# A change to a kernel

A Trainium2 kernel in Tile. Each change is traced through the code before it is run; then its result is given, and at the end why.

## The inputs

From the reference program:

~~~python
D_MODEL = 1024
BATCH = 1
SEQ = 256
DEPTH = 1
MLSTM_HEADS = 4
MLSTM_HEAD_DIM = 256
MLSTM_WIDTH = MLSTM_HEADS * MLSTM_HEAD_DIM
MLSTM_CONV = 4
MLSTM_CHUNK = 64
MOBA_HEADS = 8
MOBA_HEAD_DIM = 128
MOBA_WIDTH = MOBA_HEADS * MOBA_HEAD_DIM
MOBA_BLOCK = 256
MOBA_TOPK = 3
MOBA_Q_CHUNK = 32
NUM_BUCKETS = 32
REL_MAX_DISTANCE = 128
D_FF = 2816
FFN_CONV = 3
ALPHA = (2 * DEPTH) ** 0.25
BETA = (8 * DEPTH) ** -0.25
LN_EPS = 1e-5
SPLIT_SIZES = (MLSTM_WIDTH, MLSTM_WIDTH, MLSTM_WIDTH, MLSTM_WIDTH,
               MLSTM_HEADS, MLSTM_HEADS,
               MOBA_WIDTH, MOBA_WIDTH, MOBA_WIDTH,
               D_MODEL, D_MODEL)
N_IN = 4 * MLSTM_WIDTH + 2 * MLSTM_HEADS + 3 * MOBA_WIDTH + 2 * D_MODEL
MLSTM_V_START = 2 * MLSTM_WIDTH
MLSTM_F_START = 4 * MLSTM_WIDTH + MLSTM_HEADS
MOBA_V_START = 4 * MLSTM_WIDTH + 2 * MLSTM_HEADS + 2 * MOBA_WIDTH
kernel_name = "hybrid_mlstm_moba_convffn_deepnorm"
~~~

The reference program's inputs, by name, type and shape:

~~~text
x: float32 [1, 256, 1024]
w_in: float32 [1, 1024, 9224]
b_in: float32 [1, 9224]
conv_qk: float32 [1, 4, 2048]
mlstm_norm: float32 [1, 1024]
rel_bias: float32 [32, 8]
w_branch_a: float32 [1, 1024, 1024]
w_branch_b: float32 [1, 1024, 1024]
w_out: float32 [1, 1024, 1024]
ln1_g: float32 [1, 1024]
ln1_b: float32 [1, 1024]
w_up: float32 [1, 1024, 5632]
conv_ffn: float32 [1, 3, 5632]
w_down: float32 [1, 2816, 1024]
ln2_g: float32 [1, 1024]
ln2_b: float32 [1, 1024]
~~~

## The kernel

This version passes the check below. Parts that the changes do not touch are left out, as marked.

~~~python
import math
from contextlib import ExitStack
import numpy as np
import concourse.bass as bass
import concourse.tile as tile
from concourse import mybir
from concourse._compat import with_exitstack
F32 = mybir.dt.float32
F32R = mybir.dt.float32r
BF16 = mybir.dt.bfloat16
AF = mybir.ActivationFunctionType
ALU = mybir.AluOpType
PSUM = bass.MemoryType.PSUM
DRAM = bass.MemoryType.DRAM
P = 128
S = 256
D = 1024
KT = D // P
NG = 4
D_FF = 2816
NF = D_FF // P
NB = 32
REL_MAX = 128
ALPHA = 2.0 ** 0.25
EPS = 1e-5
ATT_SCALE = 128.0 ** -0.5
NEG = -1.0e30
LTOE = 384
WCOLS = KT * 264 + 64
V_BQM, V_BKM, V_BQB, V_BKB, V_BVB, V_BGA, V_BGB = 0, 8, 16, 24, 32, 40, 48
V_CQK, V_NORM, V_LN1G, V_LN1B, V_CFF = 56, 120, 128, 136, 144
NV = V_CFF + 3 * 2 * NF
O_QM, O_KM, O_VM, O_O, O_I, O_F = 0, 1024, 2048, 3072, 4096, 4100
O_QB, O_KB, O_VB, O_GA, O_GB = 4104, 5128, 6152, 7176, 8200
def chunk_order():
# ... lines 36 to 44 left out
    order += [("up", 20), ("up", 21), ("dn", 8), ("dn", 9), ("dn", 10)]
    assert sum(k == "up" for k, _ in order) == NF and sum(k == "dn" for k, _ in order) == NF // 2
    return order
def shift(kind, i):
    if kind in ("vm", "vb", "o"):
        return 48
    if kind in ("wa", "wb"):
        return 56
    if kind == "dn":
        return 40
    return 0 if kind == "wo" else 16
class Kernel:
    def __init__(self, ctx, tc, wst, wif, xt, x, vec, rows, bif, rel, ident, onehot, out):
        self.ctx, self.tc, self.nc = ctx, tc, tc.nc
        self.wst, self.wif_d, self.xt_d, self.x_d, self.vec_d = wst, wif, xt, x, vec
        self.rows_d, self.bif_d, self.rel_d = rows, bif, rel
        self.ident_d, self.onehot_d, self.out = ident, onehot, out
        self.order = chunk_order()
        self.raw, self.w, self.extra = {}, {}, {}
        self.evac, self.side_pe, self.side_elem, self.mixed = {}, {}, {}, {}
    def load(self, s):
        if s >= len(self.order):
            return
        t = self.stream.tile([P, 2048], F32, tag="raw", name=f"raw{s}", bufs=3)
        self.nc.sync.dma_start(t, self.wst[s])
        self.raw[s] = t
    def split_into(self, wh, wl, raw):
        self.nc.scalar.copy(wh, raw)
        self.nc.vector.tensor_sub(wl, raw, wh.bitcast(F32))
    def split(self, s):
        for f in self.split_parts(s):
            f()
    def split_parts(self, s):
        if s >= len(self.order) or s in self.w:
            return []
        raw = self.raw.pop(s)
        if s in self.extra:
            wh, wl = self.extra.pop(s)
            a = 8
        else:
            wh = self.stream.tile([P, WCOLS], F32R, tag="wh", name=f"wh{s}", bufs=3)
            wl = self.stream.tile([P, WCOLS], F32R, tag="wl", name=f"wl{s}", bufs=3)
            a = shift(*self.order[s])
        e, z, n, _ = odd(*self.order[s])
        wh, wl = (t[:, a - e:a + 2048 + z] for t in (wh, wl))
        edges = sorted({0, 256 if e else 0, 2048 if self.order[s][0] == "up" and self.order[s][1] >= 6 else 1024, 2048 - n, 2048})
        cuts = [(*(t[:, self.col(s, b):self.col(s, b) + d - b] for t in (wh, wl)), raw[:, b:d])
                for b, d in zip(edges, edges[1:])]
        self.w[s] = (wh, wl)
        return [lambda c=c: self.split_into(*c) for c in cuts]
    def col(self, s, c):
        e, z, n, _ = odd(*self.order[s])
        return c + (e if c >= 256 else 0) + (z if c >= 2048 - n else 0)
    def mm3(self, ps, ah, al, bh, bl, start, stop, first=None):
        mm = self.nc.tensor.matmul
        mm(ps, ah if first is None else first, bh, start=start, stop=False)
        mm(ps, ah, bl, start=False, stop=False)
        mm(ps, al, bh, start=False, stop=stop)
    def mm_feat(self, s, ps, xh, xl, mid=None):
        wh, wl = self.w.pop(s)
        _, _, n, first = odd(*self.order[s])
        ks = list(range(KT))
        for i, j in enumerate((1, 0) if first and n == P else (0, 1)):
            if i and mid:
                mid()
            js = ks[-1:] + ks[:-1] if first and 256 - n <= j * P else ks
            for k in js:
                a = self.col(s, k * 256 + j * P)
                self.mm3(ps[:, j, :], wh[:, a:a + P], wl[:, a:a + P], xh[:, k, :], xl[:, k, :], k == js[0],
                         k == js[-1])
    def mm_tok(self, s, ps, xh, xl, toks=(0, 1), kouter=False, ks=range(KT), first=None):
        todo = [(k, t) for k in ks for t in toks] if kouter else [(k, t) for t in toks for k in ks]
        for k, t in todo:
            c = slice(t * P, (t + 1) * P)
            a = self.col(s, k * 256)
            wh, wl = (w[:, a:a + 256] for w in self.w[s])
            self.mm3(ps[t], xh[:, k, c], xl[:, k, c], wh, wl, k == 0, k == KT - 1,
                     first if (k, t) == todo[0] else None)
    def ps_main(self, name):
        return self.psum.tile([P, 2, 256], F32, tag="mm", name=name, bufs=3)
    def ps_side(self, shape, name):
        return self.psum.tile(shape, F32, tag="sd", name=name, bufs=5)
    def run(self):
        tc, nc, ctx = self.tc, self.nc, self.ctx
        const = ctx.enter_context(tc.tile_pool(name="const", bufs=1))
        self.stream = ctx.enter_context(tc.tile_pool(name="stream", bufs=3))
        self.psum = ctx.enter_context(tc.tile_pool(name="psum", bufs=1, space=PSUM))
        dram = ctx.enter_context(tc.tile_pool(name="dram", bufs=1, space=DRAM))
        self.const = const
        ctx.enter_context(tc.manual_schedule())
        y_cm = tc.tile_pool(name="y", bufs=1, side="right")
        yp = y_cm.__enter__()
        mix_cm = tc.tile_pool(name="mix", bufs=1)
        mp = mix_cm.__enter__()
        self.yp, self.mp = yp, mp
        pre_cm = tc.tile_pool(name="pre", bufs=1)
        self.xp = xp = pre_cm.__enter__()
        warm = xp.tile([P, 512], BF16, name="warm")
        nc.vector.memset(warm, 0.0)
        wps = self.ps_side([P, 512], "warm_ps")
        for i in range(8):
            nc.tensor.matmul(wps, warm[:, :P], warm, start=True, stop=True)
        xraw = xp.tile([P, KT, S], F32, tag="xraw", name="xraw")
        xth = mp.tile([P, KT, S], F32R, name="xth")
        xtl = mp.tile([P, KT, S], F32R, name="xtl")
        self.xth, self.xtl = xth, xtl
        bo = xp.tile([P, D], F32, name="bo")
        self.bvm = mp.tile([P, D], F32, name="bvm")
        bif = xp.tile([P, 8], F32, name="bif")
        ident = const.tile([P, P], F32, name="ident")
        vec = const.tile([P, NV], F32, name="vec")
        rel = xp.tile([NB, 8], F32, name="rel")
        onehot = xp.tile([NB, LTOE], F32, name="onehot")
        self.wif = xp.tile([P, KT, 8], F32, name="wif")
        self.xfirst = mp.tile([P, P + 16], F32R, name="xfirst")[:, 16:]
        sga = yp.tile([P, KT, S], F32, name="sga")
        self.sg = {"ga": sga, "gb": yp.tile([P, KT, S], F32, name="sgb")}
        self.yah = yp.tile([P, KT, S], F32R, name="yah")
        self.yal = yp.tile([P, KT, S], F32R, name="yal")
        self.ybh = yp.tile([P, KT, S], F32R, name="ybh")
        self.ybl = yp.tile([P, KT, S], F32R, name="ybl")
        self.sigo = sigo = mp.tile([P, 2, D], F32, name="sigo")
        self.ident, self.vec = ident, vec
        raw = [self.stream.tile([P, 2048], F32, tag="raw", name=f"raw{s}", bufs=3) for s in range(2)]
        raw += [self.sg["gb"].rearrange("p k s -> p (k s)"), sigo.rearrange("p k s -> p (k s)")]
        whl = [tuple(self.stream.tile([P, WCOLS], F32R, tag=n, name=f"{n}{s}", bufs=3) for n in ("wh", "wl"))
               for s in (0, 2, 3)]
        whl.insert(1, tuple(t.rearrange("p k s -> p (k s)") for t in (self.yah, self.yal)))
        whl[2], whl[3] = (tuple(t[:, 48:48 + KT * 264] for t in whl[s]) for s in (2, 3))
        brow = sga[0:1, :, :].rearrange("p k s -> p (k s)")
        dma = nc.sync.dma_start
        cut = [(k // 4, slice(k % 4 * 512, k % 4 * 512 + 512)) for k in range(KT)]
        pieces = {0: 1, 1: 1, 2: 1, 3: 1, 4: 2, 6: 2}
        for k, (s, c) in enumerate(cut):
            dma(xraw[:, k], self.xt_d[:, k])
            for t in (2, 3, s) if k < 2 else (2, s, 3):
                if t == s:
                    dma(raw[s][:, c], self.wst[s, :, c])
                elif k in pieces:
                    d = slice(k * 256, (k + pieces[k]) * 256)
                    dma(raw[t][:, d], self.wst[t, :, d])
                if t == 3 and k == 0:
                    dma(self.wif, self.wif_d)
            if k == 3:
                dma(brow.rearrange("p (a d) -> p a d", a=2), self.rows_d[0:2, :].unsqueeze(0))
                dma(bif, self.bif_d.to_broadcast([P, 8]))
        nc.gpsimd.partition_broadcast(bo, brow[:, 0:D])
        nc.gpsimd.partition_broadcast(self.bvm, brow[:, D:2 * D])
        for t, d in ((rel, self.rel_d), (onehot, self.onehot_d), (ident, self.ident_d), (vec, self.vec_d)):
            nc.gpsimd.dma_start(t, d)
        v3 = [t.rearrange("p (k f) -> p k f", k=KT) for t in whl[3]]
        for k, (s, c) in enumerate(cut):
            self.split_into(xth[:, k], xtl[:, k], xraw[:, k])
            if k == 0:
                nc.gpsimd.tensor_copy(self.xfirst, xth[:, 0, 0:P])
            n = pieces.get(k, 0)
            d = slice(k * 256, (k + n) * 256)
            if n:
                self.split_into(whl[2][0][:, d], whl[2][1][:, d], raw[2][:, d])
            if k >= 2:
                self.split_into(whl[s][0][:, c], whl[s][1][:, c], raw[s][:, c])
            if k == 0:
                self.split_into(v3[0][:, :, 256:264], v3[1][:, :, 256:264], self.wif)
            if n:
                self.split_into(*(t[:, k:k + n, 0:256] for t in v3),
                                raw[3][:, d].rearrange("p (k f) -> p k f", k=n))
            if k < 2:
                self.split_into(whl[s][0][:, c], whl[s][1][:, c], raw[s][:, c])
        rh, rl = (xp.tile([NB, 8], F32R, name=f"rel{n}") for n in "hl")
        oneh = self.ybl.rearrange("p k s -> p (k s)")[0:NB, 0:LTOE]
        self.split_into(rh, rl, rel)
        nc.scalar.copy(oneh, onehot)
        self.step_o(whl, bo)
        for s in range(4, 9):
            if s == 7:
                self.split(4)
            self.load(s)
        g = nc.gpsimd
        self.hl = {n: (mp.tile([P, 2, S], F32R, name=n + "h"), mp.tile([P, 2, S], F32R, name=n + "l"))
                   for n in ("qm", "km", "kb")}
        self.qb = [mp.tile([P, 2, P], d, name=f"qb{n}") for n, d in (("h", F32R), ("l", F32R), ("f", F32))]
        self.kbf = mp.tile([P, 2, P], F32, name="kbf")
        self.vb = [mp.tile([P, S], d, name=f"vb{n}") for n, d in (("h", F32R), ("l", F32R), ("f", F32))]
        self.vmh = mp.tile([P, 2, 258], F32R, name="vmh")
        self.vml = mp.tile([P, 2, 258], F32R, name="vml")
        g.memset(self.vmh[:, :, 256:258].bitcast(F32), 1.0)
        g.memset(self.vml[:, :, 256:258].bitcast(F32), 0.0)
        self.cbuf = mp.tile([P, 2, S + 3], F32, name="cbuf")
        g.memset(self.cbuf[:, :, 0:3], 0.0)
        self.nM = mp.tile([P, S], F32, name="nM")
        self.nMb = mp.tile([P, S], F32, name="nMb")
        self.toe = mp.tile([P, 2, S], F32, name="toe")
        self.cv = {n: mp.tile([P, 2, S], F32, name="cv" + n) for n in ("qm", "km")}
        self.ones4 = xp.tile([4, 2 * S], F32, name="ones4")
        g.memset(self.ones4[:, 0:S], 1.0)
        g.memset(self.ones4[:, S:2 * S], 0.0)
        self.mhalf = const.tile([P, 2], F32, name="mhalf")
        g.memset(self.mhalf, -0.5)
        N = len(self.order)
        self.start_g = {}
        for s, (kind, i) in enumerate(self.order):
            if kind == "qm":
                self.start_g[i] = s
        self.pst = {}
        self.rel_bias_expand((rh, rl), oneh)
        self.gates_schedule(bif)
        for gi in range(NG):
            self.group_schedule(gi)
        self.bands = [dram.tile([2, P * LTOE], F32, name=f"band{i}") for i in range(NG)]
        self.table = dram.tile([8, LTOE], F32, name="table")
        self.mrows = dram.tile([4, S], F32, name="mrows")
        att_cm = tc.tile_pool(name="att", bufs=1)
        post_cm = tc.tile_pool(name="post", bufs=1)
        mg_cm = tc.tile_pool(name="merged", bufs=1)
        ffn_cm = tc.tile_pool(name="ffn", bufs=1)
        ahead_cm = tc.tile_pool(name="ahead", bufs=1, side="right")
# ... lines 261 to 264 left out
        for s, (kind, i) in list(enumerate(self.order))[4:]:
# ... lines 266 to 268 left out
            if s == first["wa"]:
# ... lines 270 to 274 left out
                self.mgh = mg.tile([P, KT, S], F32R, name="mgh")
                self.mgl = mg.tile([P, KT, S], F32R, name="mgl")
            if s == first["wo"]:
# ... lines 278 to 280 left out
                for j in range(2):
                    self.extra[first["up"] + j] = tuple(
                        zp.tile([P, 2112], F32R, name=f"ahead{n}{j}") for n in "hl")
            if s == first["up"]:
# ... lines 285 to 287 left out
                self.fp.tile([P, 24], F32, name="gap")
            late = s == first["up"]
            self.elem_work(s, [] if late else self.split_parts(s + 2))
            self.load(s + 5)
            if s in (first["wo"], first["wo"] + 1):
# ... lines 293 to 302 left out
    def elem_work(self, s, split=()):
        work = self.evac.pop(s - 1, [])
        work = (list(work) if isinstance(work, (list, tuple)) else [work]) + self.side_elem.pop(s, [])
        work = self.mixed.pop(s, lambda w: w)(work)
        split = list(split)
        for f in work:
            if f is not None:
                f()
            elif split:
                split.pop(0)()
        for f in split:
            f()
    def open_att(self, ap):
        self.ap = ap
        self.pt = [(ap.tile([P, 2, P], F32R, name=f"pth{i}"), ap.tile([P, 2, P], F32R, name=f"ptl{i}"),
                    ap.tile([P, P], F32, name=f"ptf{i}")) for i in range(2)]
    def copy_band(self, g):
        self.nc.gpsimd.dma_start(self.bands[g].rearrange("h (p c) -> h p c", p=P),
                                 self.table[2 * g:2 * g + 2, :].unsqueeze(1).to_broadcast([2, P, LTOE]))
    def load_band(self, g):
        src = self.bands[g][:, 127:127 + P * (LTOE - 1)].rearrange("h (p c) -> p h c", c=LTOE - 1)
        self.nc.gpsimd.dma_start(self.toe, src[:, :, 0:S])
    def step_o(self, whl, bo):
        nc = self.nc
        mm = nc.tensor.matmul
        banks = [[self.ps_side([P, 512], f"ps_o0{t}") for t in "ab"]]
        banks += [[t.rearrange("p a b -> p (a b)")[:, 0:n] for t in (self.ps_main(f"ps_o{c}a"),
# ... lines 330 to 332 left out
        def rows(k):
            a, b = (t[:, k % 4 * 512:k % 4 * 512 + 512] for t in whl[k // 4])
            for i, n in ((1, 256), (2, 264), (0, 0)) if k < 2 else ((1, 256), (0, 0), (2, 264)):
                yield (banks[i], *((t[:, k * n:k * n + n] for t in whl[i + 1]) if i else (a, b)))
        for k in range(KT):
            def go(ps, x, w, start, stop):
                for t in range(2):
                    mm(ps[t], x[:, k, t * P:(t + 1) * P], w, start=start and k == 0, stop=stop and k == KT - 1)
            for ps, wh, wl in rows(k):
                go(ps, self.xth, wh, True, False)
                go(ps, self.xtl, wh, False, False)
                go(ps, self.xth, wl, False, True)
        cols = [slice(0, 512), slice(512, 768), slice(768, D)]
        def add(i, t):
            c = cols[i]
            nc.vector.tensor_add(self.sigo[:, t, c], banks[i][t][:, 0:c.stop - c.start], bo[:, c])
        def sig(i):
            so = self.sigo[:, :, cols[i]]
            nc.scalar.activation(so, so, AF.Sigmoid)
        self.o_sums = [lambda i=i, t=t: add(i, t) for i in (2, 1) for t in range(2)]
        self.evac[3] = [lambda t=t: add(0, t) for t in range(2)] + [None, None]
        self.side_elem.setdefault(5, []).extend([lambda i=i: sig(i) for i in range(3)])
    def step_conv(self, s, n, g):
        nc = self.nc
        ps = self.ps_main(f"ps_{n}{g}")
        self.mm_feat(s, ps, self.xth, self.xtl)
        vb = (V_BQM if n == "qm" else V_BKM) + 2 * g
        ct = (0 if n == "qm" else 8) + 2 * g
        buf, cv = self.cbuf, self.cv[n]
        vec = self.vec
        def tap(t, j):
            c = V_CQK + t * 16 + ct + j
            return vec[:, c:c + 1]
        def taps():
            for j in range(2):
                nc.scalar.activation(buf[:, j, 3:], ps[:, j, :], AF.Identity, bias=vec[:, vb + j:vb + j + 1])
            for j in range(2):
                nc.vector.tensor_scalar(cv[:, j, :], buf[:, j, 3:], tap(3, j), None, op0=ALU.mult)
            for t in (2, 1, 0):
                for j in range(2):
                    nc.vector.scalar_tensor_tensor(cv[:, j, :], buf[:, j, t:t + S], tap(t, j), cv[:, j, :],
                                                   op0=ALU.mult, op1=ALU.add)
        def act():
            for m in ("qm", "km"):
                nc.scalar.activation(self.cv[m], self.cv[m], AF.Silu)
            for m in ("qm", "km"):
                self.split_into(*self.hl[m], self.cv[m])
        self.evac[s] = [taps, None, None, act] if n == "km" else [taps]
    def step_qm(self, s, g, *a):
        self.step_conv(s, "qm", g)
    def step_km(self, s, g, *a):
        self.step_conv(s, "km", g)
    def step_qb(self, s, g, *a):
        ps = self.ps_main(f"ps_qb{g}")
        self.mm_feat(s, ps, self.xth, self.xtl)
        h, l, f = self.qb
        self.evac[s] = lambda: self.split_heads(ps, V_BQB + 2 * g, slice(P, S), h, l, f)
    def step_kb(self, s, g, *a):
        ps = self.ps_main(f"ps_kb{g}")
        self.mm_feat(s, ps, self.xth, self.xtl)
        h, l = self.hl["kb"]
        self.evac[s] = lambda: self.split_heads(ps, V_BKB + 2 * g, slice(0, S), h, l, self.kbf)
    def split_heads(self, ps, voff, part, h, l, f):
        nc = self.nc
        bias = [self.vec[:, voff + j:voff + j + 1] for j in range(2)]
        for j in range(2):
            nc.scalar.activation(h[:, j, :], ps[:, j, part], AF.Identity, bias=bias[j])
        for j in range(2):
            nc.scalar.activation(f[:, j, :], ps[:, j, 0:P], AF.Identity, bias=bias[j])
        for j in range(2):
            nc.vector.scalar_tensor_tensor(l[:, j, :], ps[:, j, part], bias[j], h[:, j, :].bitcast(F32),
                                           op0=ALU.add, op1=ALU.subtract)
    def step_vm(self, s, g, *a):
        nc = self.nc
        ps = self.ps_main(f"ps_vm{g}")
        self.mm_tok(s, [ps[:, 0, :], ps[:, 1, :]], self.xth, self.xtl, first=self.xfirst)
        tmp = self.mp.tile([P, 2, 256], F32, tag="vtmp", name=f"vtmp{g}")
        def add():
            row = self.bvm[:, g * 256:(g + 1) * 256].unsqueeze(1).to_broadcast([P, 2, 256])
            nc.vector.tensor_add(tmp, ps, row)
        def cut():
            self.split_into(self.vmh[:, :, 0:256], self.vml[:, :, 0:256], tmp)
        self.evac[s] = [add, cut]
    def step_vb(self, s, g, *a):
        nc = self.nc
        ps = self.ps_main(f"ps_vb{g}")
        self.mm_tok(s, [ps[:, 0, :], ps[:, 1, :]], self.xth, self.xtl)
        h, l, f = self.vb
        def evac():
            self.split_into(h, l, ps[:, 0, :])
            nc.scalar.copy(f, ps[:, 1, :])
        self.evac[s] = evac
    def step_gate(self, s, n, g, voff):
        nc = self.nc
        ps = self.ps_main(f"ps_{n}{g}")
        self.mm_feat(s, ps, self.xth, self.xtl)
        def evac():
            for j in range(2):
                b = self.vec[:, voff + 2 * g + j:voff + 2 * g + j + 1]
                nc.scalar.activation(self.sg[n][:, 2 * g + j, :], ps[:, j, :], AF.Identity, bias=b)
        self.evac[s] = evac
    def step_ga(self, s, g, *a):
        self.step_gate(s, "ga", g, V_BGA)
    def step_gb(self, s, g, *a):
        self.step_gate(s, "gb", g, V_BGB)
    def rel_bias_expand(self, rel, onehot):
        nc = self.nc
        st = {}
        def pe():
            ps = self.ps_side([8, LTOE], "ps_rel")
            for i, r in enumerate(rel):
                nc.tensor.matmul(ps, r, onehot, start=i == 0, stop=i == 1)
            st["ps"] = ps
        def elem():
            ev = self.xp.tile([8, LTOE], F32, name="ev")
            nc.vector.tensor_scalar(ev, st["ps"], 1.0 / ATT_SCALE, None, op0=ALU.mult)
            nc.vector.memset(ev[:, 256:LTOE], NEG)
            nc.gpsimd.dma_start(self.table, ev)
            self.copy_band(0)
            self.load_band(0)
        self.side_pe.setdefault(3, []).append(pe)
        self.side_elem.setdefault(4, []).append(elem)
    def gates_schedule(self, bif):
        nc, mp = self.nc, self.xp
        st = {}
        v = nc.vector
        def e0():
            gt = mp.tile([P, 2, 8], F32, name="gt")
            for t in range(2):
                v.tensor_add(gt[:, t, :], self.psg[t][:, 256:264], bif)
            st["gt"] = gt
        def p0():
            ps = self.ps_side([4, 2, S], "ps_gt")
            for w in range(2):
                for t in range(2):
                    nc.tensor.transpose(ps[:, w, t * P:(t + 1) * P], st["gt"][:, t, 4 * w:4 * w + 4], self.ident)
            st["ps"] = ps
        def e1():
            ps = st["ps"]
            big = mp.tile([P, KT, S], F32, tag="xraw", name="gates")
            fs, t1, F, G, M, nFM, nM = (big[0:4, k, :] for k in range(7))
            v.tensor_copy(fs, ps[:, 1, :])
            v.scalar_tensor_tensor(t1, fs, -1.0, fs, op0=ALU.mult, op1=ALU.min)
            nc.scalar.activation(t1, t1, AF.Exp)
            nc.scalar.activation(t1, t1, AF.Ln, bias=1.0)
            st["g"] = fs, t1, F, G, M, nFM, nM
        def e1b():
            fs, t1, F, G, M, nFM, nM = st["g"]
            one = self.ones4[:, 0:S]
            v.scalar_tensor_tensor(fs, fs, 0.0, t1, op0=ALU.min, op1=ALU.subtract)
            v.tensor_tensor_scan(F, one, fs, 0.0, op0=ALU.mult, op1=ALU.add)
        def e1c():
            fs, t1, F, G, M, nFM, nM = st["g"]
            v.tensor_sub(G, st["ps"][:, 0, :], F)
            v.tensor_tensor_scan(M, self.ones4[:, S:2 * S], G, 0.0, op0=ALU.max, op1=ALU.max)
        def e1d():
            fs, t1, F, G, M, nFM, nM = st["g"]
            v.tensor_scalar(self.nM[0:4, :], M, -1.0, None, op0=ALU.mult)
            v.scalar_tensor_tensor(nFM, F, -1.0, M, op0=ALU.mult, op1=ALU.subtract)
            st.update(G=G, nFM=nFM)
            nc.sync.dma_start(self.mrows, self.nM[0:4, :])
        def p1():
            ps = self.ps_side([P, 2, 2, 4], "ps_gc")
            for w, n in enumerate(("G", "nFM")):
                for t in range(2):
                    nc.tensor.transpose(ps[:, w, t, :], st[n][:, t * P:(t + 1) * P], self.ident[0:4, 0:4])
            st["gc"] = ps
        def e2():
            self.gcol = self.const.tile([P, 2, 4], F32, name="gcol")
            self.floor = self.const.tile([P, 2, 4], F32, name="floor")
            nc.scalar.copy(self.gcol, st["gc"][:, 0])
            self.floor_exp = lambda: nc.scalar.activation(self.floor, st["gc"][:, 1], AF.Exp)
        b = self.start_g[0]
        self.gate_sums = e0
        self.side_pe.setdefault(b, []).append(p0)
        self.mixed[b + 1] = lambda w: w[0:1] + [None, None] + w[1:] + [e1]
        self.mixed[b + 2] = lambda w: w + [e1b, None, e1c, None, e1d]
        self.side_pe.setdefault(b + 5, []).append(p1)
        self.gate_cols = e2
    def group_schedule(self, g):
        nc = self.nc
        v, a = nc.vector, nc.scalar
        st = {}
        b = self.start_g[g]
        def row_m():
            nc.sync.dma_start(self.nMb, self.mrows[g:g + 1, :].to_broadcast([P, S]))
        def pe_s():
            qh, ql = self.hl["qm"]
            kh, kl = self.hl["km"]
            pss = self.ps_side([P, 2, S], f"pss{g}")
            for k in range(2):
                self.mm3(pss[:, 1, :], kh[:, k, 0:P], kl[:, k, 0:P], qh[:, k, :], ql[:, k, :], k == 0, k == 1)
            for k in range(2):
                nc.tensor.matmul(pss[:, 0, P:], self.cv["km"][:, k, P:], self.cv["qm"][:, k, P:],
                                 start=k == 0, stop=k == 1)
            st["pss"] = pss
        def el_w():
            if g == 0:
                self.gate_cols()
            wt = self.ap.tile([P, 3, P], F32, tag="wt", name=f"wt{g}")
            psw = self.nMb
            a.activation(wt[:, 0, :], psw[:, P:], AF.Exp, bias=self.gcol[:, 1, g:g + 1])
            a.activation(wt[:, 1:3, :], psw, AF.Exp, bias=self.gcol[:, 0, g:g + 1])
            nc.gpsimd.affine_select(wt[:, 0:2, :], wt[:, 0:2, :], pattern=[[0, 2], [1, P]], base=0,
                                    channel_multiplier=-1, compare_op=ALU.is_ge, fill=0.0)
            st["wt"] = wt
        def el_s():
            sp = st["wt"]
            src = st["pss"].rearrange("p t c -> p (t c)")[:, P:]
            v.scalar_tensor_tensor(sp.rearrange("p t c -> p (t c)"), src, 1.0 / 16.0,
                                   sp.rearrange("p t c -> p (t c)"), op0=ALU.mult, op1=ALU.mult)
            sph = self.ap.tile([P, 3, P], F32R, tag="sph", name=f"sph{g}")
            spl = self.ap.tile([P, 3, P], F32R, tag="spl", name=f"spl{g}")
            a.copy(sph, sp)
            st["sp"] = (sph, spl)
            st["spf"] = sp
        def el_s2():
            sph, spl = st["sp"]
            v.tensor_sub(spl, st["spf"], sph.bitcast(F32))
        def pe_n():
            sph, spl = st["sp"]
            n0 = self.ps_side([P, 258], f"psn0_{g}")
            n1 = self.ps_side([P, 258], f"psn1_{g}")
            vh, vl = self.vmh, self.vml
            self.mm3(n0, sph[:, 1, :], spl[:, 1, :], vh[:, 0, :], vl[:, 0, :], True, True)
            self.mm3(n1, sph[:, 2, :], spl[:, 2, :], vh[:, 0, :], vl[:, 0, :], True, False)
            self.mm3(n1, sph[:, 0, :], spl[:, 0, :], vh[:, 1, :], vl[:, 1, :], False, True)
            st["n"] = (n0, n1)
        def el_n1():
            mv = self.ap.tile([P, 2, 2], F32, tag="mv", name=f"mv{g}")
            den = self.ap.tile([P, 2], F32, tag="den", name=f"den{g}")
            scl = self.ap.tile([P, 2], F32, tag="scl", name=f"scl{g}")
            yt = self.ap.tile([P, 2, S], F32, tag="yt", name=f"yt{g}")
            bs = self.ap.tile([P, 2, 6], F32, tag="bs", name=f"bs{g}")
            n = st["n"]
            T = range(2)
# ... lines 569 to 579 left out
        def el_n1b():
            mv, den, scl, yt = st["nn"]
            n = st["n"]
            for t in range(2):
                v.scalar_tensor_tensor(yt[:, t, :], n[t][:, 0:S], mv[:, t, 0:1],
                                       self.sigo[:, t, g * S:(g + 1) * S], op0=ALU.subtract, op1=ALU.mult)
                if t == 0:
                    v.tensor_mul(scl, mv[:, :, 1], den)
            v.tensor_mul(scl, scl, den)
            v.tensor_scalar(scl, scl, EPS, None, op0=ALU.add)
            nc.gpsimd.tensor_tensor(scl, scl, self.mhalf, op=ALU.pow)
            st["yt"], st["scl"], st["den"] = yt, scl, den
        def el_n2():
            yt, scl = st["yt"], st["scl"]
            v.tensor_mul(scl, scl, st["den"])
            for t in range(2):
                a.activation(yt[:, t, :], yt[:, t, :], AF.Copy, scale=scl[:, t:t + 1])
        def pe_y():
            psy = self.ps_side([P, 2, S], f"psy{g}")
            for j in range(2):
                for t in range(2):
                    nc.tensor.transpose(psy[:, j, t * P:(t + 1) * P], st["yt"][:, t, j * P:(j + 1) * P], self.ident)
            st["psy"] = psy
        def el_y():
            for j in range(2):
                c = 2 * g + j
                gain = self.vec[:, V_NORM + c:V_NORM + c + 1]
                a.activation(self.yah[:, c, :], st["psy"][:, j, :], AF.Copy, scale=gain)
                v.scalar_tensor_tensor(self.yal[:, c, :], st["psy"][:, j, :], gain, self.yah[:, c, :].bitcast(F32),
                                       op0=ALU.mult, op1=ALU.subtract)
        def pe_l(i):
            qh, ql, qf = self.qb
            kh, kl = self.hl["kb"]
            ps = self.ps_side([P, 2, S], f"psl{g}_{i}")
            self.mm3(ps[:, 1, :], qh[:, i, :], ql[:, i, :], kh[:, i, :], kl[:, i, :], True, True)
            nc.tensor.matmul(ps[:, 0, 0:P], qf[:, i, :], self.kbf[:, i, :], start=True, stop=True)
            st["l", i] = ps
        def el_l(i):
            h = 2 * g + i
            ps = st["l", i]
            lg = self.ap.tile([P, 3, P], F32, tag="lg", name=f"lg{h}", bufs=2)
            mx = self.ap.tile([P, 2], F32, tag="mx", name=f"mx{h}", bufs=2)
            sm = self.ap.tile([P, 2], F32, tag="sm", name=f"sm{h}", bufs=2)
            seg = ((lg[:, 0, :], ps[:, 0, 0:P], self.toe[:, i, P:2 * P]),
                   (lg[:, 1:3, :].rearrange("p t c -> p (t c)"), ps[:, 1, :], self.toe[:, i, :]))
            for t, (o, p, tb) in enumerate(seg):
                v.tensor_tensor_reduce(out=o, in0=p, in1=tb, scale=ATT_SCALE, scalar=-3.0e38, op0=ALU.add, op1=ALU.max,
                                       accum_out=mx[:, t:t + 1])
# ... lines 628 to 630 left out
        def el_e(i):
            seg, mx, sm = st["m", i]
            for t, (o, p, tb) in enumerate(seg):
                a.activation(o, o, AF.Exp, bias=mx[:, t:t + 1], accum_out=sm[:, t:t + 1])
        def el_l2(i):
            seg, mx, sm = st["m", i]
            v.reciprocal(sm, sm)
            for t, (o, p, tb) in enumerate(seg):
                v.tensor_scalar(o, o, sm[:, t:t + 1], None, op0=ALU.mult)
        def pe_t(i):
            ps = self.ps_side([P, 3, P], f"pst{g}_{i}")
            for k in range(3):
                nc.tensor.transpose(ps[:, k, :], st["p", i][:, k, :], self.ident)
            st["t", i] = ps
        def el_t(i):
            th, tl, tf = self.pt[i]
            ps = st["t", i]
            self.split_into(th, tl, ps[:, 0:2, :])
            a.copy(tf, ps[:, 2, :])
        def pe_o():
            ps = self.ps_side([P, 2, S], f"pso{g}")
            vh, vl, vf = self.vb
            for i in range(2):
                th, tl, tf = self.pt[i]
                c = slice(i * P, (i + 1) * P)
                mm = nc.tensor.matmul
                mm(ps[:, i, :], vh[:, c], th, start=True, stop=False)
                mm(ps[:, i, P:], vf[:, c], tf, start=False, stop=False)
                mm(ps[:, i, :], vh[:, c], tl, start=False, stop=False)
                mm(ps[:, i, :], vl[:, c], th, start=False, stop=True)
            st["o"] = ps
        def el_o():
            ps = st["o"]
            for i in range(2):
                h = 2 * g + i
                bias = self.vec[:, V_BVB + h:V_BVB + h + 1]
                a.activation(self.ybh[:, h, :], ps[:, i, :], AF.Identity, bias=bias)
                v.scalar_tensor_tensor(self.ybl[:, h, :], ps[:, i, :], bias, self.ybh[:, h, :].bitcast(F32),
                                       op0=ALU.add, op1=ALU.subtract)
        def at(where, k, f):
            where.setdefault(b + k, []).append(f)
        if g:
            at(self.side_elem, 1, lambda: self.load_band(g))
        if g < NG - 1:
            at(self.side_elem, 6, lambda: self.copy_band(g + 1))
        o = int(g < NG - 1)
        at(self.side_elem, 3 + o, row_m)
        at(self.side_pe, 4 + o, pe_s)
        at(self.side_pe, 4 + o, lambda: pe_l(0))
        at(self.side_pe, 5 + o, lambda: pe_l(1))
        at(self.side_pe, 5 + o, pe_n)
        if o:
            self.mixed[b + 6] = lambda w: [el_w, lambda: el_l(0), w[0], lambda: el_e(0), el_s, lambda: el_l2(0),
                                           el_s2] + w[1:]
        else:
            self.mixed[b + 5] = lambda w: [w[0], el_w, lambda: el_l(0), w[1], lambda: el_e(0), el_s,
                                           lambda: el_l2(0), el_s2] + w[2:]
        if g == 0:
            at(self.side_elem, 6, lambda: self.floor_exp())
        at(self.side_pe, 6 + o, lambda: pe_t(0))
        at(self.side_pe, 6 + o, lambda: pe_t(1))
        self.mixed[b + 6 + o] = lambda w: [lambda: el_l(1), lambda: el_e(1), el_n1] + w + [lambda: el_l2(1), el_n1b]
        at(self.side_pe, 7 + o, pe_y)
        at(self.side_pe, 7 + o, pe_o)
        self.mixed[b + 7 + o] = lambda w: [lambda: el_t(0), el_n2, lambda: el_t(1)] + w
        at(self.side_elem, 8 + o, el_y)
        at(self.side_elem, 8 + o, el_o)
    def open_post(self, pp):
        nc = self.nc
        self.pp = pp
        self.xtok = pp.tile([P, 2, D], F32, name="xtok")
        nc.gpsimd.dma_start(self.xtok, self.x_d.rearrange("(t p) d -> p t d", p=P))
        self.load_ln_rows(0)
        self.x1 = pp.tile([P, 2, D], F32, name="x1")
        self.x1h = pp.tile([P, KT, S], F32R, name="x1h")
        self.x1l = pp.tile([P, KT, S], F32R, name="x1l")
    def load_ln_rows(self, i):
        self.lnrow = []
        for j in range(2):
            t = self.pp.tile([P, D], F32, tag=f"lnrow{j}", name=f"lnrow{i}{j}")
            self.nc.gpsimd.dma_start(t, self.rows_d[2 + 2 * i + j:3 + 2 * i + j, :].to_broadcast([P, D]))
            self.lnrow.append(t)
    def step_wa(self, s, c, *a):
        nc = self.nc
        ps = self.ps_main(f"ps_wa{c}")
        self.mm_feat(s, ps, self.yah, self.yal)
        def evac():
            ga = self.sg["ga"][:, 2 * c:2 * c + 2, :]
            nc.scalar.activation(ga, ga, AF.Sigmoid)
            nc.vector.tensor_mul(ga, ps, ga)
        self.evac[s] = evac
    def step_wb(self, s, c, *a):
# ... lines 723 to 725 left out
        def evac():
            ga = self.sg["ga"][:, 2 * c:2 * c + 2, :]
            gb = self.sg["gb"][:, 2 * c:2 * c + 2, :]
            h, l = self.mgh[:, 2 * c:2 * c + 2, :], self.mgl[:, 2 * c:2 * c + 2, :]
            nc.scalar.activation(gb, gb, AF.Sigmoid)
            nc.vector.tensor_mul(gb, ps, gb)
            nc.vector.tensor_add(gb, gb, ga)
            nc.scalar.copy(h, gb)
            nc.vector.tensor_sub(l, gb, h.bitcast(F32))
        self.evac[s] = evac
    def step_wo(self, s, c, *a):
        nc, v = self.nc, self.nc.vector
        if c == 0:
            self.st = [self.ln_tiles(f"1_{t}") for t in range(2)]
# ... lines 740 to 744 left out
        w0 = s - c
        def mm(t, cc, ks=range(KT)):
            self.mm_tok(w0 + cc, [self.dst[0][cc], self.dst[1][cc]], self.mgh, self.mgl, toks=(t,), ks=ks)
        def pre(t, cols, bank):
            self.ln_part(self.st[t], self.xtok[:, t, :], self.acc[t][bank], cols)
        if c == 0:
            self.mm_tok(s, [self.dst[0][0], self.dst[1][0]], self.mgh, self.mgl, kouter=True)
        elif c == 1:
            for cc in (1, 2, 3):
                mm(0, cc)
                if cc == 2:
                    pre(0, (0, 512), 0)
            def evac():
                pre(0, (512, 1024), 1)
                self.ln_scale(self.st[0])
                self.x1_tok(0)
            self.evac[s] = evac
        elif c == 2:
            mm(1, 1)
            self.w.pop(w0 + 1)
            mm(1, 2)
            self.w.pop(w0 + 2)
            self.side_pe.setdefault(s, []).append(lambda: self.x1_transpose(0, 0))
            self.evac[s] = [lambda: self.x1_split(0, 0)]
        else:
            pre(1, (0, 512), 0)
            pre(1, (512, 768), 1)
# ... lines 772 to 776 left out
            def evac():
                pre(1, (768, 1024), 2)
                self.ln_scale(self.st[1])
                self.x1_tok(1)
            self.evac[s] = evac
    def ln_tiles(self, name):
        pp = self.pp
        return {"r": pp.tile([P, D], F32, tag="lnr", name="r" + name, bufs=2),
                "bs": pp.tile([P, 3, 6], F32, tag="lnbs", name="bs" + name, bufs=2),
                "mv": pp.tile([P, 2], F32, tag="lnmv", name="mv" + name, bufs=2),
                "rs": pp.tile([P, 1], F32, tag="lnrs", name="rs" + name, bufs=2), "n": 0}
    def ln_part(self, st, res, acc, cols):
        v = self.nc.vector
        c = slice(*cols)
        v.scalar_tensor_tensor(st["r"][:, c], res[:, c], ALPHA, acc, op0=ALU.mult, op1=ALU.add)
        v.bn_stats(st["bs"][:, st["n"], :], st["r"][:, c])
        st["n"] += 1
    def ln_scale(self, st):
        nc, v = self.nc, self.nc.vector
        v.bn_aggr(st["mv"], st["bs"][:, 0:st["n"], :].rearrange("p a b -> p (a b)"))
        v.tensor_scalar(st["rs"], st["mv"][:, 1:2], EPS, None, op0=ALU.add)
        nc.gpsimd.tensor_tensor(st["rs"], st["rs"], self.mhalf[:, 0:1], op=ALU.pow)
    def ln_apply(self, out, st, cols):
        self.ln_center(st, cols)
        self.ln_gain(out, st, cols)
    def ln_center(self, st, cols):
        v = self.nc.vector
        for c in cols:
            v.scalar_tensor_tensor(st["r"][:, c], st["r"][:, c], st["mv"][:, 0:1], self.lnrow[0][:, c],
                                   op0=ALU.subtract, op1=ALU.mult)
    def ln_gain(self, out, st, cols):
        v = self.nc.vector
        for c in cols:
            v.scalar_tensor_tensor(out[:, c], st["r"][:, c], st["rs"], self.lnrow[1][:, c],
                                   op0=ALU.mult, op1=ALU.add)
    def x1_tok(self, t):
        for h in range(2):
            self.ln_apply(self.x1[:, t, :], self.st[t], [slice(h * 512 + q * 256, h * 512 + q * 256 + 256)
                                                         for q in range(2)])
    def x1_transpose(self, t, h):
        ps = self.ps_main(f"ps_t{t}{h}").rearrange("p a b -> p (a b)")
        for k in range(4):
            kk = 4 * h + k
            self.nc.tensor.transpose(ps[:, k * P:(k + 1) * P], self.x1[:, t, kk * P:(kk + 1) * P], self.ident)
        self.pst[t, h] = ps
    def x1_split(self, t, h):
        k = slice(4 * h, 4 * h + 4)
        tk = slice(t * P, (t + 1) * P)
        self.split_into(self.x1h[:, k, tk], self.x1l[:, k, tk],
                        self.pst.pop((t, h)).rearrange("p (a b) -> p a b", a=4))
    def step_up(self, s, i, *a):
# ... lines 828 to 830 left out
        if i < 2:
            for k in range(KT):
                if i == 0 and k == KT - 1:
                    self.x1_transpose(1, 0)
                for j in range(2):
                    self.mm_tok(s - i + j, [self.pt_up[j][:, t, :] for t in range(2)], self.x1h, self.x1l,
                                toks=(i,), ks=(k,))
            if i == 0:
                def trans():
                    self.x1_transpose(1, 1)
                    for h in range(2):
                        self.x1_split(1, h)
# ... lines 843 to 845 left out
            tu = self.fp.tile([P, 2, 2, S], F32, name="tu")
            def copy():
                for j in range(2):
                    self.nc.scalar.copy(tu[:, j], self.pt_up[j])
            def back():
                for j in range(2):
                    ps = self.ps_side([P, 2, S], f"ps_upT{j}")
                    for f in range(2):
                        for t in range(2):
                            self.nc.tensor.transpose(ps[:, f, t * P:(t + 1) * P], tu[:, j, t, f * P:(f + 1) * P],
                                                     self.ident)
                    self.pt_up[j] = ps
            self.evac[s] = copy
            self.back = back
            self.up_parts = [self.up_evac(j, lambda j=j: self.pt_up[j]) for j in range(2)]
            return
        ps = self.ps_main(f"ps_up{i}")
        self.mm_feat(s, ps, self.x1h, self.x1l, self.back if i == 2 else None)
        conv, gate = self.up_evac(i, lambda: ps)
        parts = [conv, None, None, gate]
        if i == 2:
# ... lines 867 to 869 left out
    def up_evac(self, i, get_ps):
        v, act, pp = self.nc.vector, self.nc.scalar, self.fp
        st = {}
        def tap(t, j):
            c = V_CFF + t * 2 * NF + j * NF + i
            return self.vec[:, c:c + 1]
        def conv():
            ps = get_ps()
            cu = st["cu"] = pp.tile([P, 2, S], F32, tag="cu", name=f"cu{i}", bufs=3)
            for j in range(2):
                act.activation(cu[:, j, :], ps[:, j, :], AF.Copy, scale=tap(2, j))
            for t in (1, 0):
                o = 2 - t
                for j in range(2):
                    v.scalar_tensor_tensor(cu[:, j, o:], ps[:, j, :S - o], tap(t, j), cu[:, j, o:],
                                           op0=ALU.mult, op1=ALU.add)
        def gate():
            cu = st["cu"]
            hh = pp.tile([P, S], F32R, tag="hh", name=f"hh{i}", bufs=6)
            hl = pp.tile([P, S], F32R, tag="hlo", name=f"hl{i}", bufs=6)
            act.activation(cu[:, 0, :], cu[:, 0, :], AF.Silu)
            v.tensor_mul(cu[:, 0, :], cu[:, 0, :], cu[:, 1, :])
            self.split_into(hh, hl, cu[:, 0, :])
            self.hid[i] = (hh, hl)
            if i == 5:
                self.load_ln_rows(1)
        return [conv, gate]
    def step_dn(self, s, d, *a):
# ... lines 898 to 903 left out
        def mm(dd, kk, t, ps, cols, fresh=0):
            w = [x.rearrange("p (k f) -> p k f", k=2)[:, kk, slice(*cols)] for x in self.w[s - d + dd]]
            k = 2 * dd + kk
            hh, hl = (x[:, t * P:(t + 1) * P] for x in self.hid[k])
            self.mm3(ps, hh, hl, w[0], w[1], k == fresh, k == NF - 1)
        def part(t, q):
            ps, cols = self.acc[t][q]
            self.ln_part(self.st[t], self.x1[:, t, :], ps, cols)
        d0 = NF // 2 - 3
        if d < d0:
# ... lines 914 to 918 left out
            return
        ks = [(d0 + i, kk) for i in range(3) for kk in range(2)]
        (p0, c0), (p1, c1) = self.acc[1]
        if d == d0:
            for k in ks:
                for q in self.acc[0]:
                    mm(*k, 0, *q)
            self.evac[s] = [lambda: part(0, 0), lambda: part(0, 1), lambda: self.ln_scale(self.st[0]),
                            lambda: self.ln2_out(0)]
        else:
            if d == d0 + 1:
                for k in ks:
                    mm(*k, 1, p0, c0)
                self.evac[s] = [lambda: part(1, 0)]
            else:
                for k in ks:
                    mm(*k, 1, p1[:, 0:256], (512, 768))
                for k in ks:
                    mm(*k, 1, self.quarter, (768, D), 2 * d0)
    def ln2_out(self, t):
        nc, st = self.nc, self.st[t]
        r, mv, rs = st["r"], st["mv"], st["rs"]
        def store(a, b):
            nc.sync.dma_start(self.out[0, t * P:(t + 1) * P, a:b], r[:, a:b])
        if t == 0:
            for h in range(2):
                self.ln_apply(r, st, [slice(h * 512 + q, h * 512 + q + 256) for q in (0, 256)])
                store(h * 512, h * 512 + 512)
            return
        self.ln_center(st, [slice(0, 256), slice(256, 512), slice(512, D)])
        for c in (slice(0, 384), slice(384, 768), slice(768, D)):
            self.ln_gain(r, st, [c])
            store(c.start, c.stop)
    def finish(self):
        ps = self.acc[1][1][0]
        st, x = self.st[1], self.x1[:, 1, :]
        self.ln_part(st, x, ps[:, 0:256], (512, 768))
        c = slice(768, D)
        v = self.nc.vector
        v.scalar_tensor_tensor(st["r"][:, c], x[:, c], ALPHA, ps[:, 256:512], op0=ALU.mult, op1=ALU.add)
        v.tensor_add(st["r"][:, c], st["r"][:, c], self.quarter)
        v.bn_stats(st["bs"][:, st["n"], :], st["r"][:, c])
        st["n"] += 1
        self.ln_scale(self.st[1])
        self.ln2_out(1)
@with_exitstack
def tile_hybrid_layer(ctx, tc, *args):
    Kernel(ctx, tc, *args).run()
def odd(kind, i):
    if kind == "kb":
        return 0, 8, 128, False
    if kind == "ga" and i < NG - 1:
        return 0, 8, 128, True
    if (kind, i) == ("up", 2):
        return 0, 8, 256, True
    if (kind, i) in (("vb", 3), ("up", 0), ("up", 1)):
        return 8, 0, 0, False
    return 0, 0, 0, False
_INS = ["wst", "wif", "xt", "x", "vec", "rows", "bif", "rel", "ident", "onehot"]
def _buckets(n):
    half = NB // 2
    nf = np.maximum(n, half).astype(np.float32)
    large = half + (np.log(nf / np.float32(half)) / math.log(REL_MAX / half) * (NB - half)).astype(np.int32)
    return np.where(n < half, n, np.minimum(large, NB - 1))
def _layout(w_in, b_in, conv_qk, mlstm_norm, rel_bias, w_branch_a, w_branch_b, w_out, ln1_g, ln1_b, w_up, conv_ffn,
            w_down, ln2_g, ln2_b, x):
    def cols(w, off, n=256):
        return w[:, off:off + n].reshape(KT, P, n).transpose(1, 0, 2).reshape(P, KT * n)
# ... lines 987 to 989 left out
    wst = np.empty((len(order), P, 2048), np.float32)
# ... lines 991 to 998 left out
        elif kind in flat:
# ... lines 1000 to 1002 left out
    def col(a):
        return a.reshape(-1, P).T
# ... lines 1005 to 1022 left out
def kernel(**inputs):
# ... lines 1024 to 1030 left out
    for name in _INS:
        a = np.ascontiguousarray(lay[name])
        arrays[f"in_{name}_dram"] = a
        args.append(nc.dram_tensor(f"in_{name}_dram", a.shape, mybir.dt.from_np(a.dtype), kind="ExternalInput").ap())
    args.append(nc.dram_tensor("out_0_dram", (1, S, D), F32, kind="ExternalOutput").ap())
# ... lines 1036 to 1040 left out
~~~

## The check

Each version is built for the chip and then run in the instruction-level simulator with its race detector on. The run must end, and the outputs must be finite and agree with the reference within bounds. A version can fail by a data race, a semaphore race, a deadlock, NaN or inf, wrong values, a read of memory that it has not written, or a refusal by the build. The simulator fills memory that was never written with NaN and refuses most reads of bytes that still belong to an earlier tile. Tile gives a tile its slot at its first write; tiles of one tag take their slots in the order in which the code first writes them, while other ready work may be reordered; a deadlock over slots is found when the kernel is built. The race detector takes semaphore waits and drains, with what follows from them, as order. Queue order serves between TensorE's matmuls and transposes, except in the row-tile case below; on another engine it does not order a compute instruction's write after an earlier compute instruction's read, whatever the distance. It also counts as data races, when nothing orders them, two engines on one PSUM bank and 32-partition quadrant, reads included; two matmuls from different row tiles of one tiling mode into one bank and quadrant; and two Pool instructions in which different Q7 cores both read or both write the same 16 partitions, the cores being counted from each operand's start partition. A wait on an engine's compute instruction covers its earlier compute instructions. Most reads of SBUF or PSUM bytes last written under another tensor's name are refused, padding included.

## Change 1, to the kernel above

~~~diff
--- before.py
+++ after.py
@@ -139,11 +139,10 @@
         self.yp, self.mp = yp, mp
         pre_cm = tc.tile_pool(name="pre", bufs=1)
         self.xp = xp = pre_cm.__enter__()
-        warm = xp.tile([P, 512], BF16, name="warm")
-        nc.vector.memset(warm, 0.0)
         wps = self.ps_side([P, 512], "warm_ps")
+        one = nc.const_aps.tensor(1.0, [P, 512], BF16)
         for i in range(8):
-            nc.tensor.matmul(wps, warm[:, :P], warm, start=True, stop=True)
+            nc.tensor.matmul(wps, one[:, :P], one, start=True, stop=True)
         xraw = xp.tile([P, KT, S], F32, tag="xraw", name="xraw")
         xth = mp.tile([P, KT, S], F32R, name="xth")
         xtl = mp.tile([P, KT, S], F32R, name="xtl")
@@ -173,19 +172,19 @@
         whl[2], whl[3] = (tuple(t[:, 48:48 + KT * 264] for t in whl[s]) for s in (2, 3))
         brow = sga[0:1, :, :].rearrange("p k s -> p (k s)")
         dma = nc.sync.dma_start
+        nc.gpsimd.dma_start(self.wif, self.wif_d)
         cut = [(k // 4, slice(k % 4 * 512, k % 4 * 512 + 512)) for k in range(KT)]
-        pieces = {0: 1, 1: 1, 2: 1, 3: 1, 4: 2, 6: 2}
-        for k, (s, c) in enumerate(cut):
-            dma(xraw[:, k], self.xt_d[:, k])
-            for t in (2, 3, s) if k < 2 else (2, s, 3):
-                if t == s:
+        for k in range(0, KT, 2):
+            d = slice(k * 256, k * 256 + 512)
+            dma(xraw[:, k:k + 2], self.xt_d[:, k:k + 2])
+            dma(raw[2][:, d], self.wst[2, :, d])
+            for t in ("three", k, k + 1) if k == 0 else (k, "three", k + 1):
+                if t == "three":
+                    dma(raw[3][:, d], self.wst[3, :, d])
+                else:
+                    s, c = cut[t]
                     dma(raw[s][:, c], self.wst[s, :, c])
-                elif k in pieces:
-                    d = slice(k * 256, (k + pieces[k]) * 256)
-                    dma(raw[t][:, d], self.wst[t, :, d])
-                if t == 3 and k == 0:
-                    dma(self.wif, self.wif_d)
-            if k == 3:
+            if k == 2:
                 dma(brow.rearrange("p (a d) -> p a d", a=2), self.rows_d[0:2, :].unsqueeze(0))
                 dma(bif, self.bif_d.to_broadcast([P, 8]))
         nc.gpsimd.partition_broadcast(bo, brow[:, 0:D])
@@ -193,23 +192,25 @@
         for t, d in ((rel, self.rel_d), (onehot, self.onehot_d), (ident, self.ident_d), (vec, self.vec_d)):
             nc.gpsimd.dma_start(t, d)
         v3 = [t.rearrange("p (k f) -> p k f", k=KT) for t in whl[3]]
-        for k, (s, c) in enumerate(cut):
-            self.split_into(xth[:, k], xtl[:, k], xraw[:, k])
+        r3 = raw[3].rearrange("p (k f) -> p k f", k=KT)
+        for k, n in ((0, 1), (1, 1), (2, 2), (4, 2), (6, 2)):
+            ks = slice(k, k + n)
+            d = slice(k * 256, (k + n) * 256)
+            two = (*(t[:, d] for t in whl[2]), raw[2][:, d])
+            if k == 0:
+                nc.vector.tensor_copy(two[0], two[2])
+            self.split_into(xth[:, ks], xtl[:, ks], xraw[:, ks])
             if k == 0:
                 nc.gpsimd.tensor_copy(self.xfirst, xth[:, 0, 0:P])
-            n = pieces.get(k, 0)
-            d = slice(k * 256, (k + n) * 256)
-            if n:
-                self.split_into(whl[2][0][:, d], whl[2][1][:, d], raw[2][:, d])
-            if k >= 2:
-                self.split_into(whl[s][0][:, c], whl[s][1][:, c], raw[s][:, c])
-            if k == 0:
+                nc.vector.tensor_sub(two[1], two[2], two[0].bitcast(F32))
                 self.split_into(v3[0][:, :, 256:264], v3[1][:, :, 256:264], self.wif)
-            if n:
-                self.split_into(*(t[:, k:k + n, 0:256] for t in v3),
-                                raw[3][:, d].rearrange("p (k f) -> p k f", k=n))
-            if k < 2:
-                self.split_into(whl[s][0][:, c], whl[s][1][:, c], raw[s][:, c])
+            else:
+                self.split_into(*two)
+            three = [lambda: self.split_into(*(t[:, ks, 0:256] for t in v3), r3[:, ks])]
+            one = [lambda s=s, c=c: self.split_into(whl[s][0][:, c], whl[s][1][:, c], raw[s][:, c])
+                   for s, c in cut[ks]]
+            for f in three + one if k < 2 else one[:1] + three + one[1:]:
+                f()
         rh, rl = (xp.tile([NB, 8], F32R, name=f"rel{n}") for n in "hl")
         oneh = self.ybl.rearrange("p k s -> p (k s)")[0:NB, 0:LTOE]
         self.split_into(rh, rl, rel)
~~~

### Trace

1. Hunks in order.
- Hunk 1: the `warm` tile (pool `pre`, 1 KiB per partition) and its DVE memset go. The eight warm matmuls read `one = nc.const_aps.tensor(1.0, [P, 512], BF16)` into `wps` (tag `sd`).
- Hunk 2: the `wif` load moves to the Pool queue. The SP loads of `xraw`, `raw[2]` and `raw[3]` go in four pairs of k; `raw[0]` and `raw[1]` stay at 512 columns; `brow` and `bif` load at k == 2.
- Hunk 3: the split loop becomes (0,1), (1,1), (2,2), (4,2), (6,2). At k = 0 the high part of stream 2 is a DVE `tensor_copy`. The order of the remaining splits changes; tags `wh` and `wl` are involved.

2. Warm matmuls. Is the operand legal? The stationary operand is `one[:, :P]`, 128 partitions by 128 bf16 columns; the moving operand is 128 by 512. The output is 512 fp32 = 2048 bytes, one bank. Both inputs are SBUF-type constants of one dtype. A repeated column is only a read, which an access pattern allows.
Who writes the constant's bytes? It is a builder constant, not a tile of this kernel, and its setup is not printed. The kernel does already give immediate biases such as `bias=1.0`. Whether a bf16 1.0 is among the registered constants is not shown, and the Trainium skill does not say. No printed line contradicts it, so it stays as a residual risk.

3. Does any reader see `wps`? None is printed; it is a dead bank. The values become 128.0 instead of 0.0, so a later user must not accumulate on them. `step_o` passes `start=start and k == 0` with True on the first product, and `mm3` passes its `start` likewise. The Trainium skill's page "PSUM — Partial Sum Buffer" says that a first matmul with the flag clears the bits over the bank and overwrites. `pe_o` opens with `start=True` over `ps[:, i, :]` too. The nonzero leftovers cannot enter a sum through these lines. For the bank's next tile, all eight writes are on PE, in program order.

4. Does the name `one` collide? The matmuls are traced before the split loop rebinds `one` to a list of lambdas, and `e1b` has its own local `one`. There is no clash.

5. Coverage of the loads, by hand.
- k = 0: `d` = 0:512, `xraw[:, 0:2]`, `raw[2]` 0:512, `raw[3]` 0:512, then t = 0 and 1, which are `raw[0]` 0:512 and 512:1024.
- k = 2: `d` = 512:1024, t = 2 gives `raw[0]` 1024:1536, then "three", then t = 3 gives 1536:2048; then `brow` and `bif`.
- k = 4: `d` = 1024:1536, `cut[4]` = (1, 0:512) and `cut[5]` = (1, 512:1024).
- k = 6: `d` = 1536:2048, `cut[6]` and `cut[7]` finish `raw[1]`.
Every column of all four raw buffers and all eight k of `xraw` are written once. The shapes of each pair agree: [128, 2, 256] for `xraw`, [128, 512] elsewhere. The partition stays in dim 0.

6. `wif` on the Pool queue. It is fp32 to a tile declared F32, so no cast is implied unless the host array differs, and `wif` was loaded without a cast on SP before. The reader is `self.split_into(v3[0][:, :, 256:264], ..., self.wif)`, traced later under the same tile name, so Tile adds the completion wait. Could Pool's order make a cycle? Pool now runs the `wif` DMA, then two `partition_broadcast` waiting on `brow`, four DMAs, then the `xfirst` copy waiting on ACT's `xth`. `brow` comes from SP, and the SP DMAs before it write `xraw` and raw buffers that nothing earlier holds. ACT's first split waits on `xraw` only. No edge returns to Pool, so there is no cycle.

7. Coverage of the splits.
- (0,1): `d` = 0:256, x k = 0, `cut[0:1]`.
- (1,1): `d` = 256:512, `cut[1:2]`.
- (2,2): `d` = 512:1024, r3[:, 2:4], `cut[2:4]`, both in stream 0.
- (6,2): `d` = 1536:2048, r3[:, 6:8], `cut[6:8]`, stream 1 at 1024:2048.
The totals are x 8 of 8, stream 2 2048 columns, stream 3 8 × 256 plus the `wif` columns 256:264, and streams 0 and 1 four cuts each. All bytes that `rows(k)` takes at n = 256, n = 264 and 512 are written.
The slice `one[:1] + three + one[1:]` at (2,2) gives one, three, one: nothing is dropped. The lambdas in `three` see `ks` late, but `f()` runs within the same trip; those in `one` bind s and c as defaults.

8. Slot order for tags `wh` and `wl`. Before, the first writes were stream 2, stream 3, stream 0. Now `tensor_copy(two[0], two[2])` writes wh2 first; `tensor_sub(two[1], ...)` writes wl2; the `wif` split writes wh3 and wl3; `one` writes wh0 and wl0. The order is 2, 3, 0 again, with three slots for three tiles. For `raw`, the order is raw0 then raw1, as before.

9. The new DVE copy. Its input is fp32 in SBUF and its output is F32R in SBUF, a legal DVE copy. Does the output round as ACT's does? DVE computes in fp32 and converts on output; other DVE instructions already write F32R (`tensor_sub` into `wl`, `yal`). The residue is then formed as `two[2] - two[0].bitcast(F32)` from whatever landed, so high plus low restores the value. Were the copy unrounded, the low part would vanish over one 256-column block with k = 0 only, a small error. This does not reach a failure on the printed lines.
The copy and the subtraction are on one engine with a read after write. The Trainium skill's "VectorE: DVE Perf Modes" warns that the DRAIN does not make that safe and a semaphore does. Both go through the same tile, so Tile's dependency tracking puts the wait in. Between them are the ACT copy of `xth` and DVE's subtraction into `xtl`.

10. Aliases. `whl[1]` is `yah`/`yal`, `raw[2]` is `sgb` and `raw[3]` is `sigo`, each under its own tile's name as before. Later writers (`add` into `sigo`, the gate activations) follow these readers in the trace. `oneh` on `ybl` is untouched. `xraw`'s tag is reused by `gates` after its last reader, now the (6,2) split. Space falls by 1 KiB. `step_o` is partly left out, but its printed loop reads only the buffers filled above.

11. Weighing. Every byte is loaded and split once, slot order is unchanged, and no queue gains a backward wait. The riskiest new access is the PE read of the bf16 constant, which rests on builder setup; next is the DVE copy into F32R, closed by the subtraction that reads the high part back. The forecast is a pass.

Verdict before the run: it passes the check (chance of passing: 88 in 100).

### Result

The version passed the check. It also gave the right result on a Trainium2 chip.

## Why change 1 passed

A near version read memory that it had not written, or went out of bounds:

~~~text
RuntimeError: Attempt to read data for sbuf tensor raw0_105 (id: 25) accessed memory that's uninitialized
~~~

From that version to this one:

~~~diff
--- before.py
+++ after.py
@@ -179,6 +179,6 @@
             dma(xraw[:, k:k + 2], self.xt_d[:, k:k + 2])
             dma(raw[2][:, d], self.wst[2, :, d])
-            for t in (3, k, k + 1) if k == 0 else (k, 3, k + 1):
-                if t == 3:
+            for t in ("three", k, k + 1) if k == 0 else (k, "three", k + 1):
+                if t == "three":
                     dma(raw[3][:, d], self.wst[3, :, d])
                 else:
~~~

The easiest place to break was the reordered load loop, where small integers stand for pieces of streams 0 and 1 and, in the near version, for stream 3 too. At k == 2 the tuple is `(k, "three", k + 1)`, that is 2, "three", 3. The last item must reach `s, c = cut[t]`, which is stream 0, columns 1536:2048.

The near version wrote `(k, 3, k + 1)` and tested `if t == 3:`. At k == 2 that is (2, 3, 3): both threes take the stream 3 branch, `raw[3]` 512:1024 is loaded twice, and `raw[0]` 1536:2048 never. The split at (2, 2) then reads `cut[3]` of stream 0, which is the message's uninitialized `raw0_105`. At k = 0, 4 and 6 no piece number equals 3, so only this quarter was lost. The string marker cannot equal a piece number, so all eight pieces load once.

The deciding rule comes from the checker: most reads of bytes never written are refused, the split's copy among them. Which pieces load follows from the code. The pass also shows the bf16 constant operand and the fp32-to-F32R `tensor_copy` accepted by the build, in the simulator and on the chip.

The trace in hindsight. The forecast was right. Step 5 decided it: it ran k = 2 by hand and found `raw[0]` 1024:1536, then "three", then 1536:2048, exactly the piece the near version lost. It did not mention that the marker's type matters, but its count closes the risk. Step 7 matched the reads to those loads. Step 2 left open whether the bf16 constant of 1.0 exists, its setup being unprinted; the result settles that it does. Step 9's doubt about the DVE rounding into F32R leads to no failure here, though no run isolates it. Step 10 touched `step_o`, which is partly left out.

To carry over. When a load loop is regrouped and one tuple mixes piece indices with a marker for another stream, expand it for every trip and check that the marker never equals an index and that each piece read later is loaded.
